# A change to a kernel

A Trainium2 kernel in raw Bass. Each change is traced through the code before it is run; then its result is given, and at the end why.

## The inputs

From the reference program:

~~~python
D_MODEL = 1024
BATCH = 1
SEQ = 256
DEPTH = 2
GRID_W = 64
CTX_LEN = 256
A_HEAD_DIM = 64
A_HEADS = D_MODEL // (2 * A_HEAD_DIM)
A_KV_HEADS = A_HEADS // 4
WINDOW = 128
A_BLOCK = WINDOW
ROPE_BASE = 10000.0
ROPE_AXIS = A_HEAD_DIM // 2
B_DV = 64
B_DK = B_DV // 2
B_HEADS = D_MODEL // (4 * B_DV)
GLA_RANK = 16
GLA_TAU = 16.0
GLA_CHUNK = 16
C_DH = 64
C_HEADS = D_MODEL // (4 * C_DH)
MLSTM_CHUNK = 64
MLSTM_CONV = 3
A_OUT = A_HEADS * A_HEAD_DIM
A_KV = A_KV_HEADS * A_HEAD_DIM
B_KW = B_HEADS * B_DK
B_VW = B_HEADS * B_DV
C_W = C_HEADS * C_DH
MIX_WIDTH = A_OUT + B_VW + C_W
IN_SPLITS = (A_OUT, A_KV, A_KV, B_KW, B_KW, B_VW, B_VW, GLA_RANK, GLA_RANK, C_W, C_W, C_W, 4 * C_HEADS, C_W)
IN_WIDTH = A_OUT + 2 * A_KV + 2 * B_KW + 2 * B_VW + 2 * GLA_RANK + 4 * C_W + 4 * C_HEADS
D_FF = 2816
FFN_RES = 0.5
N_MOD = 9
EPS = 1e-6
kernel_name = 'hybrid_headgroup_diffusion_block'
_drawn_inputs = setup_inputs
def setup_inputs(seed: int = 0) -> dict:
    key = jax.random.key(seed)
    ks = jax.random.split(key, 24)
    def nrm(k, shape, s):
        return jax.random.normal(k, shape, jnp.float32) * s
    n_l = DEPTH
    return {
        'x': nrm(ks[0], (BATCH, SEQ, D_MODEL), 1.0),
        'c': nrm(ks[1], (BATCH, D_MODEL), 1.0),
        'ctx': nrm(ks[2], (BATCH, CTX_LEN, D_MODEL), 1.0),
        'c_ctx': nrm(ks[3], (D_MODEL,), 1.0),
        'ada_w': nrm(ks[4], (n_l, D_MODEL, N_MOD * D_MODEL), D_MODEL ** -0.5),
        'ada_b': nrm(ks[5], (n_l, N_MOD * D_MODEL), 0.02),
        'norm_g': 1.0 + nrm(ks[6], (n_l, 6, D_MODEL), 0.02),
        'ffn1_wg': nrm(ks[7], (n_l, D_MODEL, D_FF), D_MODEL ** -0.5),
        'ffn1_wu': nrm(ks[8], (n_l, D_MODEL, D_FF), D_MODEL ** -0.5),
        'ffn1_wd': nrm(ks[9], (n_l, D_FF, D_MODEL), D_FF ** -0.5),
        'ffn2_wg': nrm(ks[10], (n_l, D_MODEL, D_FF), D_MODEL ** -0.5),
        'ffn2_wu': nrm(ks[11], (n_l, D_MODEL, D_FF), D_MODEL ** -0.5),
        'ffn2_wd': nrm(ks[12], (n_l, D_FF, D_MODEL), D_FF ** -0.5),
        'w_in': nrm(ks[13], (n_l, D_MODEL, IN_WIDTH), D_MODEL ** -0.5),
        'b_in': nrm(ks[14], (n_l, IN_WIDTH), 0.02),
        'w_out': nrm(ks[15], (n_l, MIX_WIDTH, D_MODEL), MIX_WIDTH ** -0.5),
        'attn_sink': nrm(ks[16], (n_l, A_HEADS), 0.5),
        'gla_w_alpha': nrm(ks[17], (n_l, 2, GLA_RANK, B_KW), GLA_RANK ** -0.5),
        'gla_b_alpha': nrm(ks[18], (n_l, 2, B_KW), 0.1),
        'gla_norm': 1.0 + nrm(ks[19], (n_l, B_VW), 0.02),
        'mlstm_conv': nrm(ks[20], (n_l, MLSTM_CONV, 2 * C_W), MLSTM_CONV ** -0.5),
        'mlstm_f_bias': jnp.linspace(3.0, 6.0, C_HEADS, dtype=jnp.float32) + nrm(ks[21], (n_l, 2, C_HEADS), 0.1),
        'mlstm_norm': 1.0 + nrm(ks[22], (n_l, C_W), 0.02),
    }
def setup_inputs(seed=0):
    import zlib
    import numpy as np
    out = dict(_drawn_inputs(seed))
    spreads = {}
    factors = {}
    for name, (base, spread) in spreads.items():
        noise = np.random.default_rng([zlib.crc32(name.encode()), seed]).standard_normal(out[name].shape)
        drawn = base * np.exp(spread * noise) if base else spread * noise
        out[name] = jnp.asarray(drawn.astype(out[name].dtype))
    for name, factor in factors.items():
        out[name] = (out[name] * factor).astype(out[name].dtype)
    return out
~~~

## The kernel

This version passes the check below. Parts that the changes do not touch are left out, as marked.

~~~python
import math
from contextlib import ExitStack
import concourse.bass as bass
from concourse import mybir
ALU = mybir.AluOpType
ACT = mybir.ActivationFunctionType
F32 = mybir.dt.float32
F32R = mybir.dt.float32r
U32 = mybir.dt.uint32
AX_X = mybir.AxisListType.X
P = 128
DM = 1024
KT = DM // P
LAT = 256
CTX = 256
TOK = LAT + CTX
TT = TOK // P
DEPTH = 2
D_FF = 2816
FT = D_FF // P
# ... lines 21 to 25 left out
A_HEADS, A_DIM, A_GROUPS = 8, 64, 2
B_HEADS, B_DK, B_DV = 4, 32, 64
C_HEADS, C_DIM = 4, 64
# ... lines 29 to 59 left out
    for layer in range(DEPTH):
        for q in range(2):
            units += [(f"gu{q}", layer, 2 * KT * P)] * FT
            units += [(f"dn{q}", layer, FT // 2 * P)] * (2 * KT)
            if q == 0:
                units += [("in", layer, 2 * KT * P)] * (N_PROJ // 2)
                units += [("small", layer, KT * P)]
                units += [("out", layer, 2 * KT * P)] * (KT // 2)
    return units
def hybrid_block_kernel(nc, x, c, ctx_in, c_ctx, ada_w, ada_b, norm_g, ffn1_wg, ffn1_wu, ffn1_wd, ffn2_wg, ffn2_wu,
                        ffn2_wd, w_in, b_in, w_out, attn_sink, gla_w_alpha, gla_b_alpha, gla_norm, mlstm_conv,
                        mlstm_f_bias, mlstm_norm, k_ident, k_rot, k_swap, k_cos, k_sin, k_band, k_level, k_sel, out):
    units = weight_units()
    with ExitStack() as stack:
        cursor = [(nc.sbuf_base + 63) // 64 * 64]
        def sized(shape, dt):
            return (math.prod(shape[1:]) * 4 + 31) // 32 * 32
        def place(name, shape, dt, offset):
            return nc.alloc_sbuf_tensor_at(name, shape, dt, offset=offset)
        def own(name, shape, dt=F32):
            offset = cursor[0]
            cursor[0] += sized(shape, dt)
            return place(name, shape, dt, offset)
        def overlay(start, size, tensors):
            made, offset = [], start
            for name, shape, dt in tensors:
                made.append(place(name, shape, dt, offset))
                offset += sized(shape, dt)
            assert offset <= start + size, (tensors[0][0], offset - start, size)
            return made
        ROWB = KT * TOK * 4
        H = own("H", [P, KT, TOK])
        U_AT, U_SIZE = cursor[0], 2 * ROWB
        cursor[0] += U_SIZE
        HT_AT, HT_SIZE = cursor[0], 2 * FT * TOK * 4
        cursor[0] += HT_SIZE
# ... lines 96 to 101 stand in the diff
        sq_sum = tmp_b[0]
        rstd = own("rstd", [P, TOK])
        ident = own("ident", [P, P])
        ones = own("ones", [P, P])
        mod = [own(f"mod{la}", [P, N_MOD, KT, 2]) for la in range(DEPTH)]
        vec1 = [own(f"vec1_{la}", [P, MOD_TILES + 6 * KT]) for la in range(DEPTH)]
        vec2 = [own(f"vec2_{la}", [P, N_VEC2]) for la in range(DEPTH)]
        silu_c = own("silu_c", [P, 2 * KT])
        eps_col = own("eps_col", [P, 1])
        assert cursor[0] <= nc.sbuf_top, (cursor[0], nc.sbuf_top)
        u_hi, u_lo = overlay(U_AT, U_SIZE, [("u_hi", [P, KT, TOK], F32R), ("u_lo", [P, KT, TOK], F32R)])
        ht_hi, ht_lo = overlay(HT_AT, HT_SIZE, [("ht_hi", [P, FT, TOK], F32R), ("ht_lo", [P, FT, TOK], F32R)])
        (Y_ffn,) = overlay(U_AT, U_SIZE, [("Y_ffn", [P, KT, TOK], F32)])
        (Y_mix,) = overlay(HT_AT, HT_SIZE, [("Y_mix", [P, KT, TOK], F32)])
        (first_u,) = overlay(U_AT, U_SIZE, [("ada_first_u", [P, KT, 4 * P], F32)])
        (rows_x, rows_c, *rest) = overlay(HT_AT, HT_SIZE, [
            ("rows_x", [P, TT, DM], F32), ("rows_c", [2 * KT, P], F32),
            *((f"rows_v{i}", [P, P], F32) for i in range(2 * DEPTH)),
            *((f"ada_first{g}", [P, KT, 4 * P], F32) for g in range(FIRST_GROUPS - 1))])
        rows_v, ada_first = rest[:2 * DEPTH], rest[2 * DEPTH:] + [first_u]
        (proj, v_tok, vm_tok, y_tok, rot, swap, cos, sin, band, level_mask, w_alpha, sink, gate_sel, f_bias,
         gla_cross) = overlay(HT_AT, HT_SIZE, [
             ("proj", [P, N_PROJ, TOK], F32), ("v_tok", [P, TT, 3 * P], F32),
             ("vm_tok", [P, TT, C_HEADS, C_DIM + 1], F32), ("y_tok", [P, TT, DM], F32), ("rot", [P, P], F32),
             ("swap", [P, P], F32), ("cos", [P, LAT], F32), ("sin", [P, LAT], F32), ("band", [P, 2, P], F32),
             ("level_mask", [P, len(MASKED) + 1, P], F32), ("w_alpha", [2 * RANK, 2, P], F32),
             ("sink", [P, A_HEADS], F32), ("gate_sel", [GATE_ROW + 4 * C_HEADS, 2, 64], F32),
# ... lines 129 to 135 stand in the diff
            U_AT, U_SIZE, [("k_swapped", [P, TOK], F32), *((f"probs{i}", [P, TOK], F32) for i in range(3)),
                           *((f"probs_t{i}", [P, 4, P], F32) for i in range(2)),
                           *((n, [P, n_att], F32) for n in ("row_max", "neg_max", "row_sum", "sink_exp")),
                           ("neg_sink", [P, A_HEADS], F32)])
        probs, probs_t = [prob0, prob1, prob2], [pt0, pt1]
        (gla_cum, gx0, gx1, gk0, gk1, gla_diag, bt_col) = overlay(U_AT, U_SIZE, [
            *((n, [P, 2, TOK], F32) for n in ("gla_cum", "gla_x0", "gla_x1", "gla_kq0", "gla_kq1")),
            ("gla_diag", [P, B_HEADS, TT, P], F32), ("bt_col", [P, 2], F32)])
        gla_x, gla_kq = [gx0, gx1], [gk0, gk1]
        gla_z = gk0
        (g_f, g_i, g_b, g_max, wc0, wc1, xg0, xg1, a_col, em_col, c_den) = overlay(U_AT, U_SIZE, [
            *((n, [64, TOK], F32) for n in ("g_f", "g_i", "g_b", "g_max")),
            *((f"w_c{i}", [P, 3, 2, LAT], F32) for i in range(2)), *((f"xg{i}", [P, TT, P], F32) for i in range(2)),
            *((n, [P, TT, 64], F32) for n in ("a_col", "em_col")), ("c_den", [P, TT], F32)])
        w_c, xg = [wc0, wc1], [xg0, xg1]
        ln_c, ln_sq, ln_s = overlay(U_AT, U_SIZE, [
            ("ln_c", [P, TT * 4, 64], F32), ("ln_sq", [P, TT * 4, 64], F32), ("ln_s", [P, 4, TT * 4], F32)])
        bank = [stack.enter_context(nc.psum_tensor(f"bank{i}", [P, 512], F32)) for i in range(8)]
        mod_acc = bank[6][:, 0:2 * MOD_TILES]
        def sem(name):
            return stack.enter_context(nc.semaphore(name))
        raw_loaded = [sem(f"raw_loaded{s}") for s in range(2)]
        hi_ready = [sem(f"hi_ready{s}") for s in range(2)]
        lo_ready = [sem(f"lo_ready{s}") for s in range(2)]
        unit_used = [sem(f"unit_used{s}") for s in range(2)]
        ada_loaded = [sem(f"ada_loaded{s}") for s in range(2)]
        ada_used = [sem(f"ada_used{s}") for s in range(2)]
        first_loaded = [sem(f"first_loaded{g}") for g in range(FIRST_GROUPS)]
        first_used = sem("first_used")
        (c_loaded, x_loaded, ones_ready, eps_ready, rows_cleared, rows_loaded, c_silu, c_turned, c_ready, x_turned, x_copied,
         rows_turned, vec_ready, mod_step, out_turned, out_copied, out_stored, mix_cleared, mix_loaded) = (
            sem(n) for n in ("c_loaded", "x_loaded", "ones_ready", "eps_ready", "rows_cleared", "rows_loaded", "c_silu",
                             "c_turned", "c_ready", "x_turned", "x_copied", "rows_turned", "vec_ready", "mod_step",
# ... lines 169 to 172 left out
        MIX = ("proj_ready", "v_turned", "v_ready", "vm_ready", "rot_done", "rope_step", "swap_done",
# ... lines 174 to 178 left out
               "p_ready", "num_done", "hid_step", "ml_ln", "ml_sqrt", "y_tok_ready", "yt_turned", "yt_full", "yt_hi", "yt_ready")
# ... lines 180 to 216 left out
        def tile_of(buf, at, k):
            return buf[:, at + k * P:at + (k + 1) * P]
# ... lines 219 to 223 left out
        for layer in range(DEPTH):
# ... lines 225 to 237 left out
        for n, (kind, layer, _) in enumerate(units):
# ... lines 239 to 243 left out
        def _(sp):
# ... lines 245 to 276 left out
            def tiles(n, src, runs):
                s = n % 2
                sp.wait_ge(lo_ready[s], n // 2)
                for at, col, m in runs:
                    dst = raw[s][:, at // P * P * KT:(at // P + 1) * P * KT].rearrange("p (k c) -> p k c", k=KT)
                    sp.dma_start(dst[:, :, at % P:at % P + m], src[:, :, col:col + m]).then_inc(raw_loaded[s], 16)
# ... lines 283 to 389 left out
        def _(act):
# ... lines 391 to 394 left out
            def norm_in(layer, q, z, T):
# ... lines 396 to 403 left out
                for k in range(KT):
                    act.wait_ge(norm["scaled"], KT * z + k + 1)
                    for st in range(T // LAT):
                        part = tmp_b[k % 2][:, st * LAT:(st + 1) * LAT]
                        ins = nc.scalar.activation(part, part, ACT.Identity, bias=mod[layer][:, 3 * q, k, st:st + 1],
                                                   scale=mod[layer][:, 3 * q + 1, k, st:st + 1])
                    ins.then_inc(norm["moded"], 1)
# ... lines 411 to 474 left out
                act.wait_ge(m["sink_step"], 2)
                nc.scalar.activation(sink_exp[:, 0:N], sink_exp[:, 0:N], ACT.Exp).then_inc(m["sink_done"], 1)
            def gla(layer, m, T):
                z = gla_x[0][:].rearrange("p a t -> p (a t)")
                act.wait_ge(m["gla_z_ready"], 2)
                nc.scalar.activation(z, gla_z[:].rearrange("p a t -> p (a t)"), ACT.Abs).then_inc(m["gla_act"], 1)
                act.wait_ge(m["gla_act"], 1)
                nc.scalar.activation(z, z, ACT.Exp, scale=-1.0).then_inc(m["gla_act"], 1)
                act.wait_ge(m["gla_act"], 2)
                nc.scalar.activation(z, z, ACT.Ln, bias=1.0).then_inc(m["gla_act"], 1)
                def put(lev):
                    dst = gla_pair if lev == 0 else gla_diag
                    for h in range(B_HEADS):
                        act.wait_ge(m["gla_mm"], B_HEADS * lev + h + 1)
                        nc.scalar.activation(dst[:, h, :, :].rearrange("p a b -> p (a b)")[:, 0:T],
                                             bank[(lev % 2) * 4 + h][:, 0:T], ACT.Copy).then_inc(m["gla_put_act"], 1)
                for lev in range(len(LEVELS)):
                    act.wait_ge(m["gla_xk"], 2 * lev + 2)
                    act.wait_ge(m["gla_xq"], 2 * lev + 2)
                    nc.scalar.activation(gla_x[lev % 2][:, :, 0:T], gla_x[lev % 2][:, :, 0:T], ACT.Exp,
                                         scale=1.0 / TAU).then_inc(m["gla_ex"], 1)
                    if lev in (1, 2):
                        put(lev - 1)
                act.wait_ge(m["gla_bt"], 2)
                act.wait_ge(m["gla_k"], len(LEVELS))
                act.wait_ge(m["gla_qs"], len(LEVELS))
                for d in range(2):
                    nc.scalar.activation(gla_x[0][:, d, 0:LAT], gla_cum[:, d, 0:LAT], ACT.Exp, scale=1.0 / TAU)\
                        .then_inc(m["gla_cx"], 1)
                    nc.scalar.activation(gla_x[0][:, d, LAT:TOK], gla_cum[:, d, LAT:TOK], ACT.Exp, scale=-1.0 / TAU,
                                         bias=bt_col[:, d:d + 1]).then_inc(m["gla_cx"], 1)
                for h in range(B_HEADS):
# ... lines 507 to 512 stand in the diff
                    act.wait_ge(m[ln], 6 * g + 5)
                    nc.scalar.activation(ln_s[:, 2, 8 * g:8 * g + 8], ln_s[:, 1, 8 * g:8 * g + 8], ACT.Sqrt,
                                         bias=eps_col[:], scale=1.0 / 64).then_inc(m[root], 1)
            def mlstm(layer, m, T):
                act.wait_ge(m["gate_row"], 1)
                nc.scalar.activation(g_b[:], g_f[:], ACT.Abs).then_inc(m["gate_act"], 1)
                act.wait_ge(m["gate_act"], 1)
                nc.scalar.activation(g_b[:], g_b[:], ACT.Exp, scale=-1.0).then_inc(m["gate_act"], 1)
                act.wait_ge(m["gate_act"], 2)
                nc.scalar.activation(g_b[:], g_b[:], ACT.Ln, bias=1.0).then_inc(m["gate_act"], 1)
                act.wait_ge(m["gate_turned"], 2)
                nc.scalar.activation(a_col[:].rearrange("p a b -> p (a b)"), bank[6][:, 0:TT * 64], ACT.Copy)\
                    .then_inc(m["gate_col"], 1)
                nc.scalar.activation(em_col[:].rearrange("p a b -> p (a b)"), bank[6][:, TT * 64:2 * TT * 64], ACT.Exp,
                                     scale=-1.0).then_inc(m["gate_col"], 1)
                act.wait_ge(m["gate_col"], 2)
                for x in range(2 * C_HEADS):
                    h, d = x // 2, x % 2
                    r = 32 * d + h
                    W = w_c[x % 2]
                    wait(act, m["num_done"], x - 1)
                    act.wait_ge(m["g_done"], x + 1)
                    act.wait_ge(m["xg_ready"], x + 1)
                    last = None
                    for grp in range(T // LAT):
                        for si in range(2):
                            tt = 2 * grp + si
                            last = nc.scalar.activation(W[:, grp, si, si * P:(si + 1) * P], xg[x % 2][:, tt, :], ACT.Exp,
                                                        bias=a_col[:, tt, r:r + 1])
                        si = d
                        ti = 1 - d
                        last = nc.scalar.activation(W[:, grp, si, ti * P:(ti + 1) * P],
# ... lines 545 to 551 left out
            def gates_and_conv(layer, m, T):
                act.wait_ge(m["conv"], 12)
                for j in range(4):
                    Tj = T if j == 0 else TOK
                    nc.scalar.activation(qk_conv[:, j, 0:Tj], qk_conv[:, j, 0:Tj], ACT.Silu).then_inc(m["qk_ready"], 1)
                nc.scalar.activation(proj[:, T_GG:T_GG + 2, 0:T], proj[:, T_GG:T_GG + 2, 0:T], ACT.Silu).then_inc(m["qk_ready"], 1)
                nc.scalar.activation(proj[:, T_OG:T_OG + 2, 0:T], proj[:, T_OG:T_OG + 2, 0:T], ACT.Sigmoid).then_inc(m["qk_ready"], 1)
# ... lines 559 to 561 left out
                        act.wait_ge(m["yt_turned"], f + 1)
                        src = bank[f][:, 0:T]
                    else:
                        act.wait_ge(m["yt_full"], f - 3)
                        src = tmp_b[f % 2][:, 0:T]
                    nc.scalar.activation(u_hi[:, f, 0:T], src, ACT.Copy).then_inc(m["yt_hi"], 1)
            def project_out(layer, z, T):
                n0 = first_unit["out", layer]
                for t in range(KT):
                    if t % 2 == 0:
                        split_hi(act, n0 + t // 2 + 1)
                    unit_done(act, n0, 0, 2, t // 2)
                    post_tile(Y_mix, z, t, t % 2, T)
                mean_root(T, post["ss_done"], post["ss_rms"], z + 1)
            act.wait_ge(c_loaded, 48)
            nc.scalar.activation(rows_c[:], rows_c[:], ACT.Silu).then_inc(c_silu, 1)
            act.wait_ge(c_turned, 1)
            nc.scalar.activation(silu_c[:], bank[0][:, 0:2 * KT], ACT.Copy).then_inc(c_ready, 1)
            for k in range(KT):
                act.wait_ge(x_turned, k + 1)
                nc.scalar.activation(H[:, k, :], bank[k % 4][:], ACT.Copy).then_inc(x_copied, 1)
            act.wait_ge(rows_turned, 2 * DEPTH)
            for la in range(DEPTH):
                nc.scalar.activation(vec1[la][:], bank[4][:, la * P:la * P + MOD_TILES + 6 * KT], ACT.Copy).then_inc(vec_ready, 1)
                nc.scalar.activation(vec2[la][:], bank[4][:, (2 + la) * P:(2 + la) * P + N_VEC2], ACT.Copy).then_inc(vec_ready, 1)
            split_hi(act, 0)
            for layer in range(DEPTH):
                m, z = mixer, 3 * layer
                norm_in(layer, 0, z, TOK)
                gate_up(layer, 0, 2 * layer, TOK)
                down(layer, 0, z, TOK)
                norm_in(layer, 1, z + 1, TOK)
                project(layer, m)
# ... lines 595 to 601 stand in the diff
                norm_in(layer, 2, z + 2, T)
                gate_up(layer, 1, 2 * layer + 1, T)
                down(layer, 1, z + 2, T)
            for t in range(LAT // P):
                for g in range(2):
                    act.wait_ge(out_turned, 2 * t + g + 1)
                    nc.scalar.activation(Y_ffn[:, 2 * t + g, :], bank[2 * t + g][:], ACT.Copy).then_inc(out_copied, 1)
        @block.vector
        def _(dve):
            def invert(need, need_count, ready, ready_count, T):
                dve.wait_ge(need, need_count)
                nc.vector.reciprocal(rstd[:, 0:T], rstd[:, 0:T]).then_inc(ready, 1)
                dve.wait_ge(ready, ready_count)
            def norm_in(layer, q, z, T):
                invert(norm["rms_ready"], z + 1, norm["rstd_ready"], z + 1, T)
                def low(k):
                    dve.wait_ge(norm["uhi_ready"], KT * z + k + 1)
                    nc.vector.tensor_tensor(u_lo[:, k, 0:T], tmp_b[k % 2][:, 0:T], u_hi[:, k, 0:T].bitcast(F32),
                                            ALU.subtract).then_inc(norm["u_ready"], 1)
                for k in range(KT):
                    wait(dve, norm["u_ready"], KT * z + k - 1)
                    nc.vector.tensor_tensor(tmp_b[k % 2][:, 0:T], H[:, k, 0:T], rstd[:, 0:T], ALU.mult)\
                        .then_inc(norm["scaled"], 1)
                    if k >= 1:
                        low(k - 1)
                low(KT - 1)
            def gate_up(layer, q, g, T):
                n0 = first_unit[f"gu{q}", layer]
                def body(i):
                    for j in range(2):
                        f = 2 * i + j
                        ahead_of(split_lo, dve, n0, i, 2, j + 1)
                        dve.wait_ge(gated["silu_ready"], FT * g + f + 1)
# ... lines 635 to 641 left out
            def add_squares(z, t, b, T, first):
                dve.wait_ge(post["ysq_ready"], KT * z + t + 1)
                if first:
                    ins = nc.vector.tensor_copy(sq_sum[:, 0:T], tmp_a[b][:, 0:T])
                else:
                    dve.wait_ge(post["ysq_added"], KT * z + t)
                    ins = nc.vector.tensor_tensor(sq_sum[:, 0:T], sq_sum[:, 0:T], tmp_a[b][:, 0:T], ALU.add)
                ins.then_inc(post["ysq_added"], 1)
            def post_norm(layer, q, z, T, Y):
# ... lines 651 to 656 left out
                for k in range(KT):
# ... lines 658 to 660 left out
                    for st in range(T // LAT):
                        cols = slice(st * LAT, (st + 1) * LAT)
                        ins = nc.vector.scalar_tensor_tensor(H[:, k, cols], tmp_b[k % 2][:, cols],
                                                             mod[layer][:, 3 * q + 2, k, st:st + 1], H[:, k, cols],
                                                             ALU.mult, ALU.add)
                    ins.then_inc(post["h_added"], 1)
# ... lines 667 to 675 left out
            def modulation(layer, m0, m1, done_tiles, before):
# ... lines 677 to 681 left out
                def step(ins):
                    n[0] += 1
                    ins.then_inc(mod_step, 1)
# ... lines 685 to 761 left out
            def gla(layer, m, T):
# ... lines 763 to 790 left out
                    nc.vector.tensor_tensor(xq[:, :, 1, :], f[:, :, 1, :], f[:, :, 0, half - 1:half].to_broadcast(shape),
                                            ALU.subtract).then_inc(m["gla_xq"], 1)
                    nc.vector.tensor_tensor(xq[:, :, 0, :], b[:, :, 0, :], b[:, :, 1, 0:1].to_broadcast(shape),
                                            ALU.subtract).then_inc(m["gla_xq"], 1)
                def put(lev):
                    for h in range(B_HEADS):
                        dve.wait_ge(m["gla_mm"], B_HEADS * lev + h + 1)
                        dve.wait_ge(m["gla_put_act"], B_HEADS + h + 1)
                        wait(dve, m["gla_put"], B_HEADS * (lev - 3) + h + 1)
                        nt = T // P
                        nc.vector.copy_predicated(gla_diag[:, h, 0:nt, :],
                                                  level_mask[:, lev - 2, :].bitcast(U32).unsqueeze(1).to_broadcast([P, nt, P]),
                                                  bank[(lev % 2) * 4 + h][:, 0:T].rearrange("p (a b) -> p a b", b=P))\
                            .then_inc(m["gla_put"], 1)
                dve.wait_ge(m["gla_q"], 1)
                exponents(0)
                for lev in range(len(LEVELS)):
                    if lev + 1 < len(LEVELS):
                        exponents(lev + 1)
                    dve.wait_ge(m["gla_ex"], lev + 1)
                    wait(dve, m["gla_mm"], B_HEADS * (lev - 1))
                    nc.vector.tensor_tensor(gla_kq[lev % 2][:, 1, 0:T], proj[:, T_GQ, 0:T], gla_x[lev % 2][:, 1, 0:T],
                                            ALU.mult).then_inc(m["gla_qs"], 1)
                    if lev >= 3:
                        put(lev - 1)
                last = len(LEVELS)
                dve.wait_ge(m["gla_mm"], B_HEADS * (last - 1))
                nc.vector.tensor_scalar(gla_kq[last % 2][:, 1, 0:T], proj[:, T_GQ, 0:T], 2.0, None, ALU.mult).then_inc(m["gla_qs"], 1)
                put(last - 1)
                put(last)
                dve.wait_ge(m["gla_cx"], 4)
                kq = gla_kq[0]
                for cols, tile in ((slice(0, LAT), T_GQ), (slice(LAT, TOK), T_GK)):
# ... lines 824 to 829 stand in the diff
                n = 0
                for g, src in enumerate(sources):
                    if ready is not None:
                        dve.wait_ge(ready, g + 1)
                    G = slice(8 * g, 8 * g + 8)
                    shape = [P, 8, 64]
                    def bc(row):
                        return ln_s[:, row, G].unsqueeze(2).to_broadcast(shape)
                    y = y_tok[:, 2 * g:2 * g + 2, at:at + 256].rearrange("p t (h d) -> p t h d", d=64)
                    nc.vector.tensor_reduce(ln_s[:, 0, G], src, AX_X, ALU.add).then_inc(m[ln], 1)
                    dve.wait_ge(m[ln], n + 1)
                    nc.vector.tensor_scalar(ln_s[:, 3, G], ln_s[:, 0, G], -1.0 / 64, None, ALU.mult).then_inc(m[ln], 1)
                    dve.wait_ge(m[ln], n + 2)
                    nc.vector.tensor_tensor(ln_c[:, G, :], src, bc(3), ALU.add).then_inc(m[ln], 1)
                    dve.wait_ge(m[ln], n + 3)
                    nc.vector.tensor_tensor(ln_sq[:, G, :], ln_c[:, G, :], ln_c[:, G, :], ALU.mult).then_inc(m[ln], 1)
                    dve.wait_ge(m[ln], n + 4)
                    nc.vector.tensor_reduce(ln_s[:, 1, G], ln_sq[:, G, :], AX_X, ALU.add).then_inc(m[ln], 1)
                    dve.wait_ge(m[root], g + 1)
                    nc.vector.reciprocal(ln_s[:, 0, G], ln_s[:, 2, G]).then_inc(m[ln], 1)
                    n += 6
                    dve.wait_ge(m[ln], n)
                    for t in range(2):
                        four = slice(8 * g + 4 * t, 8 * g + 4 * t + 4)
                        ins = nc.vector.tensor_tensor(y[:, t], ln_c[:, four, :],
                                                ln_s[:, 0, four].unsqueeze(2).to_broadcast([P, 4, 64]), ALU.mult)
                    if at == 768:
                        ins.then_inc(m["y_tok_ready"], 1)
            def convolution(layer, m, T):
                def view(t, n):
                    return t.rearrange("p (s t) -> p s t", t=LAT) if n == TOK else t.unsqueeze(1)
                for tap in (1, 0, 2):
                    for j in range(4):
                        Tj = T if j == 0 else TOK
                        w = vec2[layer][:, V_CONV + 4 * tap + j:V_CONV + 4 * tap + j + 1]
                        dst, src = view(qk_conv[:, j, 0:Tj], Tj), view(proj[:, T_MQ + j, 0:Tj], Tj)
                        if tap == 1:
                            ins = nc.vector.tensor_scalar(dst, src, w, None, ALU.mult)
                        else:
                            dve.wait_ge(m["conv"], (4 if tap == 0 else 8) - 4 + j + 1)
                            d, s = (dst[:, :, 1:LAT], src[:, :, 0:LAT - 1]) if tap == 0 else (dst[:, :, 0:LAT - 1], src[:, :, 1:LAT])
                            ins = nc.vector.scalar_tensor_tensor(d, s, w, d, ALU.mult, ALU.add)
                        ins.then_inc(m["conv"], 1)
            def mlstm(layer, m, T):
                NQ = T // P
                dve.wait_ge(m["gate_mm"], 2)
                nc.vector.tensor_scalar(g_f[:], bank[6][0:64, :], f_bias[:], None, ALU.add).then_inc(m["gate_row"], 1)
                nc.vector.tensor_copy(g_i[:], bank[7][0:64, :]).then_inc(m["gate_row"], 1)
                dve.wait_ge(m["gate_act"], 3)
                dve.wait_ge(m["gate_row"], 2)
                nc.vector.scalar_tensor_tensor(g_f[:], g_f[:], 0.0, g_b[:], ALU.min, ALU.subtract).then_inc(m["gate_row"], 1)
                dve.wait_ge(m["gate_row"], 3)
                nc.vector.memset(g_b[:], 0.0).then_inc(m["gate_row"], 1)
                nc.vector.memset(g_max[:], 0.0).then_inc(m["gate_row"], 1)
                dve.wait_ge(m["gate_row"], 5)
                def scans(out_t, in_t, op0, base):
                    for part in range(2):
                        for d in range(2):
                            r = slice(32 * d, 32 * d + C_HEADS)
                            cols = slice(LAT, TOK) if part == 0 else slice(0, LAT)
                            o, x = out_t[r, cols], in_t[r, cols]
                            end = TOK - 1 if d == 0 else LAT
                            first = 0.0 if part == 0 else out_t[r, end:end + 1]
                            one = ones[r, 0:1].to_broadcast([C_HEADS, LAT])
                            if d == 1:
                                o, x = o[:, ::-1], x[:, ::-1]
                            if op0 == ALU.mult:
                                ins = nc.vector.tensor_tensor_scan(o, one, x, first, ALU.mult, ALU.add)
                            else:
                                ins = nc.vector.tensor_tensor_scan(o, x, x, first, ALU.max, ALU.max)
                            ins.then_inc(m["gate_row"], 1)
                        dve.wait_ge(m["gate_row"], base + 2 * part + 2)
                scans(g_b, g_f, ALU.mult, 5)
                nc.vector.tensor_tensor(g_i[:], g_i[:], g_b[:], ALU.subtract).then_inc(m["gate_row"], 1)
                dve.wait_ge(m["gate_row"], 10)
                scans(g_max, g_i, ALU.max, 10)
                nc.vector.tensor_tensor(g_b[:], g_b[:], g_max[:], ALU.add).then_inc(m["gate_row"], 1)
                dve.wait_ge(m["gate_col"], 2)
                dve.wait_ge(mix_loaded, 16 * 12 * (layer + 1))
                def heads_done(x):
# ... lines 910 to 914 left out
                    def step(ins):
                        nonlocal n
                        n += 1
                        ins.then_inc(m["hid_step"], 1)
# ... lines 919 to 962 left out
                    if f >= 6:
                        dve.wait_ge(m["yt_ready"], 4 + f - 6 + 1)
                    gain = V_GLAN + f - 4
                    gate = T_GG + f - 4
                    nc.vector.scalar_tensor_tensor(tmp_b[f % 2][:, 0:T], bank[f][:, 0:T], vec2[layer][:, gain:gain + 1],
                                                   proj[:, gate, 0:T], ALU.mult, ALU.mult).then_inc(m["yt_full"], 1)
                    if f == 4:
                        for f2 in range(4):
                            low(f2)
                    if f >= 5:
                        low(f - 1)
                low(KT - 1)
            def project_out(layer, z, T):
                n0 = first_unit["out", layer]
                for t in range(KT):
                    if t % 2 == 0:
                        split_lo(dve, n0 + t // 2 + 1)
                    add_squares(z, t, t % 2, T, t == 0)
            split_lo(dve, 0)
            for layer in range(DEPTH):
                m, z = mixer, 3 * layer
                done = modulation(layer, *[(0, 2, 0), (0, 3, 102)][layer], 15 * layer)
                norm_in(layer, 0, z, TOK)
                gate_up(layer, 0, 2 * layer, TOK)
                done = modulation(layer, *[(2, 8, 44), (3, 9, 124)][layer], done)
                down(layer, 0, z, TOK)
                if layer == 0:
                    modulation(layer, 8, 9, 52, done)
                post_norm(layer, 0, z, TOK, Y_ffn)
                norm_in(layer, 1, z + 1, TOK)
                n0 = first_unit["in", layer]
                for u in range(N_PROJ // 2 + 1):
                    split_lo(dve, n0 + u + 1)
# ... lines 996 to 1002 stand in the diff
                post_norm(layer, 1, z + 1, T, Y_mix)
                norm_in(layer, 2, z + 2, T)
                gate_up(layer, 1, 2 * layer + 1, T)
                down(layer, 1, z + 2, T)
                post_norm(layer, 2, z + 2, T, Y_ffn)
        @block.tensor
        def _(pe):
            def begin(n, i=0, per=1):
                s, k = n % 2, n // 2 + per * i
                pe.wait_ge(lo_ready[s], k + 1)
                return s
            def ada_tile(j, order, k):
                s = order % 2
                pe.wait_ge(ada_loaded[s], 16 * k + 16)
                for kk in range(KT):
                    last = nc.tensor.matmul(mod_acc[:, bass.ds(j * 2, 2)], ada_slot[s][:, kk, :], silu_c[:, kk:2 * KT:KT],
                                            start=(kk == 0), stop=(kk == KT - 1))
                last.then_inc(ada_used[s], 1)
            def ada_run(j0, count, order):
                def body(i):
                    for t in range(2):
                        ada_tile(i * 2 + (j0 + t), order + t, order // 2 + i)
                steps(pe, count // 2, body)
            def first_tile(j):
                g, t = j // 4, j % 4
                pe.wait_ge(first_loaded[g], 16)
                for kk in range(KT):
                    last = nc.tensor.matmul(mod_acc[:, 2 * j:2 * j + 2], ada_first[g][:, kk, t * P:(t + 1) * P],
                                            silu_c[:, kk:2 * KT:KT], start=(kk == 0), stop=(kk == KT - 1))
                last.then_inc(first_used, 1)
            def norm_in(z, T):
                for k in range(KT):
                    pe.wait_ge(norm["sq_ready"], KT * z + k + 1)
# ... lines 1036 to 1110 left out
            def attention(layer, m, NQ):
# ... lines 1112 to 1116 left out
                def mlstm_values(g, b):
                    for tt in range(2 * g, 2 * g + 2):
                        for v in range(2):
                            at = (tt % 2 * 2 + v) * P
                            last = nc.tensor.transpose(b[:, at:at + P], proj[:, T_MV + v, tt * P:(tt + 1) * P], ident[:])
# ... lines 1122 to 1135 left out
                def scores(i):
# ... lines 1137 to 1142 left out
                    if qb < 2:
                        nc.tensor.matmul(b[:], q, keys[r:r + A_DIM, :], start=True, stop=False)
                        other = slice((1 - qb) * P, (2 - qb) * P)
                        ins = nc.tensor.matmul(b[:, other], ident[:], band[:, qb, :], start=False, stop=True)
                    else:
                        ins = nc.tensor.matmul(b[:, 0:CTX], q, keys[r:r + A_DIM, LAT:TOK], start=True, stop=True)
                    ins.then_inc(m["score"], 1)
# ... lines 1150 to 1174 left out
            def gla(layer, m, T):
# ... lines 1176 to 1207 left out
                for g in range(T // LAT):
                    for tt in range(2 * g, 2 * g + 2):
                        for h in range(B_HEADS):
# ... lines 1211 to 1213 left out
                            at = tt % 2 * 256 + h * B_DV
                            for e, (sc, st) in enumerate(terms):
                                last = nc.tensor.matmul(bank[g][:, at:at + B_DV], sc, v_tok[:, st, P + h * B_DV:P + (h + 1) * B_DV],
                                                        start=(e == 0), stop=(e == len(terms) - 1))
                    last.then_inc(m["gla_o"], 1)
            def mlstm(layer, m, T):
# ... lines 1220 to 1224 left out
                for which, rows in enumerate((g_i, g_b)):
                    for tt in range(TT):
                        at = (which * TT + tt) * 64
                        last = nc.tensor.transpose(bank[6][:, at:at + 64], rows[:, tt * P:(tt + 1) * P], ident[0:64, 0:64])
# ... lines 1229 to 1231 left out
                def keys_queries(h):
# ... lines 1233 to 1235 left out
                    blocks = [(0, 0, 0), (1, 2, 0)] + ([(2, 2, LAT)] if T == TOK else [])
                    for b, st0, t0 in blocks:
                        for si in range(2):
                            st = st0 + si
                            last = nc.tensor.matmul(bank[b0 + b][:, si * LAT:(si + 1) * LAT],
                                                    qk_conv[r, 2 + h // 2, st * P:(st + 1) * P],
                                                    qk_conv[r, h // 2, t0:t0 + LAT], start=True, stop=True)
                    last.then_inc(m["kq_done"], 1)
                def numerators(x):
                    h, d = x // 2, x % 2
                    W = w_c[x % 2]
                    pe.wait_ge(m["p_ready"], x + 1)
                    wait(pe, m["hid_step"], 5 * x)
                    for tt in range(NQ):
                        grp, ti = tt // 2, tt % 2
                        cols = slice(ti * P, (ti + 1) * P)
                        terms = [(W[:, grp, si, cols], 2 * grp + si) for si in range(2) if (si <= ti if d == 0 else si >= ti)]
                        if grp == 0:
                            terms += [(W[:, 2, j, cols], 2 + j) for j in range(2)]
                        at = tt * (C_DIM + 1)
                        for e, (wt, st) in enumerate(terms):
                            last = nc.tensor.matmul(bank[7][:, at:at + C_DIM + 1], wt, vm_tok[:, st, h, :],
                                                    start=(e == 0), stop=(e == len(terms) - 1))
                    last.then_inc(m["num_done"], 1)
                for x in range(2 * C_HEADS):
                    h, d = x // 2, x % 2
                    if d == 0:
                        keys_queries(h)
                    wait(pe, m["w_ready"], x)
                    row = 32 * d + h
                    nc.tensor.matmul(bank[6][:], ident[0:64, row:row + 1].to_broadcast([64, P]), g_max[:], start=True, stop=True)                        .then_inc(m["g_done"], 1)
                    if x >= 1:
                        numerators(x - 1)
                numerators(2 * C_HEADS - 1)
            def turn_y(layer, m, T):
                pe.wait_ge(m["y_tok_ready"], T // LAT)
                for f in range(KT):
                    for tt in range(T // P):
                        last = nc.tensor.transpose(bank[f][:, tt * P:(tt + 1) * P], y_tok[:, tt, f * P:(f + 1) * P], ident[:])
                    last.then_inc(m["yt_turned"], 1)
            pe.wait_ge(c_loaded, 48)
            pe.wait_ge(c_silu, 1)
            nc.tensor.transpose(bank[0][:, 0:2 * KT], rows_c[:], ident[0:2 * KT, 0:2 * KT]).then_inc(c_turned, 1)
            pe.wait_ge(x_loaded, 32)
            pe.wait_ge(c_ready, 1)
            for k in range(KT):
                wait(pe, x_copied, k - 3)
                for tt in range(TT):
                    last = nc.tensor.transpose(bank[k % 4][:, tt * P:(tt + 1) * P], rows_x[:, tt, k * P:(k + 1) * P], ident[:])
                last.then_inc(x_turned, 1)
            for j in range(FIRST_TILES - 4):
                first_tile(j)
            pe.wait_ge(rows_loaded, 16 * DEPTH * (8 + len(BIAS_RUNS)))
            for la in range(DEPTH):
                for v in range(2):
                    at = (2 * v + la) * P
                    nc.tensor.transpose(bank[4][:, at:at + P], rows_v[2 * la + v][:], ident[:]).then_inc(rows_turned, 1)
            pe.wait_ge(ones_ready, 1)
            for layer in range(DEPTH):
                m, z = mixer, 3 * layer
                if layer in ada_apart:
                    _, j0, count = ada_apart[layer]
                    ada_run(j0, count, ada_order[layer])
                norm_in(z, TOK)
                gate_up(layer, 0, 2 * layer, z, TOK)
                down(layer, 0, 2 * layer, z, TOK)
                norm_in(z + 1, TOK)
                project(layer, m, z + 1)
                T = width(layer, 1)
                attention(layer, m, T // P)
                gla(layer, m, T)
# ... lines 1307 to 1370 left out
~~~

## The check

Each version is built for the chip and then run in the instruction-level simulator with its race detector on. The run must end, and the outputs must be finite and agree with the reference within bounds. A version can fail by a data race, a semaphore race, a deadlock, NaN or inf, wrong values, a read of memory that it has not written, or a refusal by the build. The simulator fills memory that was never written with NaN and refuses most reads of bytes that still belong to an earlier tile. The race detector takes semaphore waits and drains, with what follows from them, as order. Queue order serves between TensorE's matmuls and transposes, except in the row-tile case below; on another engine it does not order a compute instruction's write after an earlier compute instruction's read, whatever the distance. It also counts as data races, when nothing orders them, two engines on one PSUM bank and 32-partition quadrant, reads included; two matmuls from different row tiles of one tiling mode into one bank and quadrant; and two Pool instructions in which different Q7 cores both read or both write the same 16 partitions, the cores being counted from each operand's start partition. A wait on an engine's compute instruction covers its earlier compute instructions. Most reads of SBUF or PSUM bytes last written under another tensor's name are refused, padding included.

## Change 1, to the kernel above

~~~diff
--- before.py
+++ after.py
@@ -96,6 +96,7 @@
         raw = [own(f"raw{s}", [P, 2 * KT * P]) for s in range(2)]
         w_hi = [own(f"w_hi{s}", [P, 2 * KT * P], F32R) for s in range(2)]
         w_lo = [own(f"w_lo{s}", [P, 2 * KT * P], F32R) for s in range(2)]
+        ADA_AT = cursor[0]
         ada_slot = [own(f"ada_slot{s}", [P, KT, P]) for s in range(2)]
         tmp_a = [own(f"tmp_a{i}", [P, TOK]) for i in range(2)]
         tmp_b = [own(f"tmp_b{i}", [P, TOK]) for i in range(2)]
@@ -129,7 +130,7 @@
              ("f_bias", [64, 1], F32), ("gla_cross", [P, B_HEADS, 2, LAT], F32)])
         (gla_pair,) = overlay(HT_AT, HT_SIZE, [("gla_pair", [P, B_HEADS, TT, P], F32)])
         hid, hid_tmp = overlay(HT_AT, HT_SIZE, [("hid", [P, TT, C_HEADS, C_DIM], F32), ("hid_tmp", [P, TT, C_DIM], F32)])
-        (qk_conv,) = overlay(HT_AT + HT_SIZE - ROWB // 2 - 64, ROWB // 2 + 64, [("qk_conv", [P, 4, TOK], F32)])
+        (qk_conv,) = overlay(ADA_AT, ROWB // 2, [("qk_conv", [P, 4, TOK], F32)])
         n_att = A_HEADS * TT
         (rope_tmp,) = overlay(U_AT, U_SIZE, [("rope_tmp", [P, 5, LAT], F32)])
         (k_swapped, prob0, prob1, prob2, pt0, pt1, row_max, neg_max, row_sum, sink_exp, neg_sink) = overlay(
@@ -507,6 +508,7 @@
                     act.wait_ge(m["gla_cmm"], h + 1)
                     nc.scalar.activation(gla_cross[:, h, :, :].rearrange("p a b -> p (a b)"), bank[4 + h][:], ACT.Copy)\
                         .then_inc(m["gla_cput"], 1)
+                gates_and_conv(layer, m, T)
                 head_norm(m, "gla_ln", "gla_sqrt", T // LAT)
             def head_norm(m, ln, root, streams):
                 for g in range(streams):
@@ -595,7 +597,6 @@
                 T = width(layer, 1)
                 attention(layer, m, T // P)
                 gla(layer, m, T)
-                gates_and_conv(layer, m, T)
                 mlstm(layer, m, T)
                 turn_y(layer, m, T)
                 project_out(layer, z + 1, T)
@@ -824,6 +825,7 @@
                     nc.vector.tensor_tensor(kq[:, :, cols], gla_x[0][:, :, cols],
                                             proj[:, tile, cols].unsqueeze(1).to_broadcast([P, 2, LAT]), ALU.mult)\
                         .then_inc(m["gla_cqk"], 1)
+                convolution(layer, m, T)
                 head_norm(m, "gla_ln", "gla_sqrt", [bank[g][:].rearrange("p (n d) -> p n d", d=64) for g in range(T // LAT)],
                           m["gla_o"], 512)
             def head_norm(m, ln, root, sources, ready, at):
@@ -996,7 +998,6 @@
                 T = width(layer, 1)
                 attention(layer, m, T // P)
                 gla(layer, m, T)
-                convolution(layer, m, T)
                 mlstm(layer, m, T)
                 turn_y(layer, m, T)
                 project_out(layer, z + 1, T)
~~~

### Trace

1. Hunks in order.
 - `ADA_AT = cursor[0]` marks the start of the two `ada_slot` tensors.
 - `qk_conv` moves from the tail of HT to `ADA_AT`, with room `ROWB // 2`.
 - ACT: `gates_and_conv` goes into `gla`, before `head_norm`, and leaves the main loop. It touches `conv`, `qk_ready`, `qk_conv` and `proj`.
 - DVE: `convolution` goes into `gla`, before `head_norm`, and leaves the gap between `gla` and `mlstm`. It touches `conv`, `qk_conv`, `proj` and, for the tap weights, `vec2`.

2. Space. `ROWB` is 8·512·4 = 16384, so the room is 8192 B. `qk_conv` takes 4·512·4 = 8192 B per partition, so the overlay's assert holds with equality. Each `ada_slot` takes 8·128·4 = 4096 B, so the pair is covered exactly and `tmp_a` is untouched. The cursor grows by nothing.

3. Could an ada load land in the slots while `qk_conv` is live? In layer 0 the calls `modulation(layer, 8, 9, 52, done)` and the earlier ones run on DVE before the mixer. In layer 1 the last count, 124 = 52 + 72, is asked for before `down`. The loads issued between these points, and what gates them, are on left-out lines. This stays open, and the finding below does not need it.

4. Are the bytes of `qk_conv` written under that name before they are read? Tap 1 writes `dst` whole for each j (`T` columns for j = 0, otherwise 512), and taps 0 and 2 then accumulate after `dve.wait_ge(m["conv"], ...)`: j + 1 for tap 0, j + 5 for tap 2. ACT waits for 12 before Silu. The increments are 3·4 = 12, so this closes.

5. Can the new order deadlock? ACT reaches `gates_and_conv` after its `gla_cput` copies. DVE reaches `convolution` after `gla_cx` 4 and its `gla_cqk` products, which precede those copies, and the convolution waits only on its own increments. Then ACT's Sqrt waits for `gla_ln` 6g + 5, which DVE supplies after the convolution. There is no cycle.

6. Does `qk_ready` still imply that DVE has finished with banks 0 and 1, which hold the `gla_o` sources? It no longer does: Silu can now precede `head_norm`. However, PE's transposes of `g_i` and `g_b` precede `keys_queries(0)` in its queue, and finished rows exist only after DVE's `gate_row` steps, which follow `head_norm`. The exact wait is on left-out lines; the rows' data dependence makes this a weak suspicion.

7. What waits left the gap between `head_norm` and `mlstm` on DVE? Formerly `convolution` stood there, and its `dve.wait_ge(m["conv"], j + 1)` waited on DVE instructions issued after `head_norm`, covering all of `head_norm`'s reads. Now the neighbours are direct. The last instructions of `head_norm` are
 `ins = nc.vector.tensor_tensor(y[:, t], ln_c[:, four, :], ...)` for t = 0, 1, with an increment only `if at == 768`. The gla call passes 512, so they signal nothing. The last wait before them is `dve.wait_ge(m[ln], n)`.
 Next comes `mlstm`: `dve.wait_ge(m["gate_mm"], 2)`, then the `tensor_scalar` into `g_f[:]`, then the `tensor_copy` into `g_i[:]`.

8. Do these share bytes? `ln_c` starts at `U_AT` and holds 16·64·4 = 4096 B. `g_f` is U+0..2047 and `g_i` is U+2048..4095, on partitions 0–63.
 - Layer 0, two streams: the final pair, g = 1, reads `ln_c` rows 8–15, which are U+2048..4095, exactly the bytes of `g_i`. The g = 0 pair is covered by the `gla_ln` waits inside g = 1.
 - Layer 1, with T = LAT, one stream: the final pair reads rows 0–7, U+0..2047, exactly the bytes of `g_f`.

9. Could `gate_mm` carry the order? PE increments it, and its waits are on left-out lines. Yet the final multiplies raise no semaphore, and the first DVE increment after them is `gate_row` from the `g_f` write itself, which waits for `gate_mm`. No PE wait that can be met before `gate_mm` can therefore cover those reads. In layer 0 the `g_i` copy follows `g_f` with no wait on `gate_row` 1 between. The later `gate_row` waits come too late.

10. Does the queue supply the order? The check states that on an engine other than TensorE queue order does not put a write after an earlier read. The Trainium skill's VectorE page describes a DRAIN between ops, but calls it a start-to-start gap and not a data-visibility fence. The write into `g_i` over bytes that the last `ln_c` multiply reads is left unordered.

11. Weighing. The unordered write after read in layer 0 is there on every schedule and is met before any output is compared. The slot-prefetch question is only possible. The forecast is a data race, first on `g_i` against `ln_c` in layer 0.

Verdict before the run: it fails with a data race (chance of passing: 4 in 100).

### Result

The version failed with a data race.

~~~text
RaceCondition: Single-core race (core 0)
WRITE(g_i_129) without proper synchronization with prior op READ(ln_c_139) which is DVE instruction #383, but this WRITE is only synchronized with DVE instructions through #382.
Prior Instruction I-3782 : DVE TensorTensor wait:S[gla_ln]>=12 out=[dt.float32@y_tok_93_set+2560:[[4096, 128], [1, 256]]] in=[dt.float32@ln_c_139_set+512:[[1024, 128], [1, 256]], dt.float32@ln_s_141_set+8:[[64, 128], [1, 4], [0, 64]]] op=AluOpType.mult 
Current Instruction I-3786 : DVE TensorCopy out=[dt.float32@g_i_129_set:[[512, 64], [1, 512]]] in=[dt.float32@bank7_set:[[512, 64], [1, 512]]]  update:S[gate_row]++1
~~~

## Trying a fix

Steps 7 to 10 found this fault. Instruction #383 (I-3782) is the g = 1, t = 1 multiply, behind `gla_ln` 12; I-3786 is the `g_i` copy. A repair can signal the last gla multiply and wait before `mlstm`, which also covers layer 1's `g_f`.

~~~diff
--- before.py
+++ after.py
@@ -858,4 +858,7 @@
                     if at == 768:
                         ins.then_inc(m["y_tok_ready"], 1)
+                    elif g == len(sources) - 1:
+                        ins.then_inc(m[ln], 1)
+                        dve.wait_ge(m[ln], n + 1)
             def convolution(layer, m, T):
                 def view(t, n):
~~~

The last gla multiply raises `gla_ln` to 13 in layer 0 and 7 in layer 1, and DVE waits for it before `g_f` and `g_i`. ACT's waits for 5 and 11 count earlier, ordered increments, so they stay valid. The main risks are a refill of the `ada_slot` bytes while `qk_conv` lives, and a left-out wait that relied on the convolution following `head_norm`. Chance of passing: 73 in 100.

The patched version passed the check.

The run confirms that the one added increment and wait cure the fault for the check, with the change kept; no chip ran the version. The cause misreads I-3782: its `ln_s_141_set+8` is column 8 of row 0, so `8 * g + 4 * t` gives g = 1, t = 0, not "t = 1". The wait holds DVE's next writes until the last multiply ends, and the count of 7 in layer 1 rests on left-out lines.

## Why change 1 failed

The deciding rule comes from the check: outside TensorE, queue order does not put a write after an earlier read. Before the change, `convolution` stood between `gla` and `mlstm`, and its `conv` waits covered the unsignalled multiplies.

A chip is likely unharmed. The Trainium skill's PSUM page calls the VectorE queue strict FIFO, and its VectorE page describes a pipeline flush after each op.

On a chip. Only the checker objects to this; by the code and the pages no harm to the result on a chip follows (not run).

The trace in hindsight. The forecast was right, and by the real cause. Steps 7 and 8 decided it: the removed `conv` waits, and g = 1 reading rows 8–15 over `g_i`. Step 9's reasoning agrees with the message.

Step 3 (loads into the ada slots) and step 6 (banks 0 and 1) rested on left-out lines. The patched version passes with the move of `qk_conv` kept, so the simulator finds neither to be a fault there. Step 8's layer 1 case relies on `width(layer, 1)`, which is not printed, and the failing run stopped in layer 0 before it.

To carry over. When a block is moved from between two others on an engine other than TensorE, list the waits that went with it and check whether they covered earlier unsignalled reads whose bytes the next block writes, under the same name or through an overlay.
